# A change to a kernel

A Trainium2 kernel in raw Bass. Each change is traced through the code before it is run; then its result is given, and at the end why.

## The inputs

From the reference program:

~~~python
D_MODEL = 2048
BATCH = 1
SEQ = 256
DEPTH = 1
CHUNK = 64
N_MIXERS = 4
CONV_KERNEL = 31
LN_EPS = 1e-5
RWKV_HEAD_DIM = 64
RWKV_HEADS = D_MODEL // RWKV_HEAD_DIM
DECAY_LORA = 96
AAA_LORA = 96
GATE_LORA = 256
GN_EPS = 64e-5
SHORT_KERNEL = 3
FOX_HEAD_DIM = 128
FOX_HEADS = D_MODEL // FOX_HEAD_DIM
Q_BLOCK = 128
D_FF = 4 * D_MODEL
RMS_EPS = 1e-6
D_MIX = D_MODEL
D_POOL = D_MIX // 2
POOL_WINDOWS = (2, 4, 8, 16)
N_POOL_GROUPS = len(POOL_WINDOWS)
POOL_GROUP = D_POOL // N_POOL_GROUPS
D_ATTN = D_MIX - D_POOL
N_HEADS = 8
HEAD_DIM = D_ATTN // N_HEADS
IDX_HEADS = 16
IDX_DIM = 64
INDEXER_SCALE = (IDX_HEADS * IDX_DIM) ** -0.5
MAX_TOPK = 256
N_BUCKETS = 32
MAX_DISTANCE = 128
PEER_HEADS = 8
PEER_KEYS = 128
N_EXPERTS = PEER_KEYS * PEER_KEYS
PEER_QDIM = 256
PEER_HALF = PEER_QDIM // 2
PEER_TOPK = 16
PEER_CHUNK = 128
ALPHA = (2 * DEPTH) ** 0.25
BETA = (8 * DEPTH) ** -0.25
NEG_INF = -1e30
D_IN = sum(SPLIT_SIZES)
_drawn_inputs = setup_inputs
def setup_inputs(seed=0):
    out = dict(first_inputs(seed))
    for name, value in second_inputs(seed + 1).items():
        if name != "x":
            out[name + "_2"] = value
    return out
def setup_inputs(seed=0):
    import zlib
    import numpy as np
    out = dict(_drawn_inputs(seed))
    spreads = {}
    factors = {'norm1_g': 3.041,
     'cc_b_in': 3.117,
     'cc_ln_g': 2.944,
     'cc_ln_b': 3.298,
     'ln2_b_2': 2.79,
     'norm2_g': 3.358,
     'cc_dw_b': 3.354,
     'cc_b_out': 3.996}
    for name, (base, spread) in spreads.items():
        noise = np.random.default_rng([zlib.crc32(name.encode()), seed]).standard_normal(out[name].shape)
        drawn = base * np.exp(spread * noise) if base else spread * noise
        out[name] = __import__('jax').numpy.asarray(drawn.astype(out[name].dtype))
    for name, factor in factors.items():
        out[name] = (out[name] * factor).astype(out[name].dtype)
    return out
~~~

## The kernel

This version passes the check below. Parts that the changes do not touch are left out, as marked.

~~~python
from contextlib import ExitStack
import concourse.bass as bass
from concourse import mybir
F32 = mybir.dt.float32
F32R = mybir.dt.float32r
U32 = mybir.dt.uint32
ACT = mybir.ActivationFunctionType
ALU = mybir.AluOpType
AX = mybir.AxisListType.X
P = 128
TOK = 256
NT = TOK // P
D = 2048
KT = D // P
# ... lines 15 to 22 left out
HEADS = 8
# ... lines 24 to 43 left out
G_IN, G_OUT, G_MLP, G_PROJ, G_MIX, G_QRY, G_END = 0, 8, 12, 44, 54, 58, 62
# ... lines 45 to 58 left out
CHUNKS = ((0, 2), (2, 4), (4, 8), (8, 12), (12, 16))
C_ID, C_ONE, C_IOTA, C_CAUSAL, C_CNT, C_HOT, C_ALPHA, C_END = 0, 128, 256, 384, 896, 1920, 2304, 2432
V_N1, V_N2, V_FIN, V_BV, V_BG, V_DWB, V_LNG, V_LNB, V_BOUT, V_L1G, V_L1B, V_PSC, V_END = (
# ... lines 62 to 65 left out
def build(nc, a, out):
    with ExitStack() as ctx:
# ... lines 68 to 77 left out
        X = at("X", o_x, [P, KT, TOK])
# ... lines 79 to 83 left out
        raw = at("raw", o_raw, [P, 4, 4, 512])
# ... lines 85 to 88 left out
        VT = at("VT", o, [P, V_END]); o += V_END * 4
# ... lines 90 to 92 left out
        rstd = at("rstd", o, [P, TOK]); o += TOK * 4
# ... lines 94 to 124 left out
        score = at("score", o_z + 59 * KB + 256, [P, TOK])
# ... lines 126 to 136 left out
        qh = at("qh", o_z, [P, KT // 2, TOK])
# ... lines 138 to 219 left out
        bank = [psum(f"bank{m}") for m in range(4)]
        misc = [psum(f"misc{m}") for m in range(4)]
        x_banks = misc + bank[1:4] + bank[0:1]
        scratch = nc.dram_tensor("bias_rows", [HEADS * P * 384], F32).ap()
# ... lines 224 to 227 left out
        sub_used = sem("sub_used")
        bank_done = sems(*[f"bank_done{m}" for m in range(4)])
        bank_free = sems(*[f"bank_free{m}" for m in range(4)])
# ... lines 231 to 236 left out
        rbB_ok, brow_ps, brow_ok, brow_out = sems("rbB_ok", "brow_ps", "brow_ok", "brow_out")
        conv_step, dve_step, diag_ok, taps_ps = sems("conv_step", "dve_step", "diag_ok", "taps_ps")
        rsq_ok, hidh_ok, hid_ok = sems("rsq_ok", "hidh_ok", "hid_ok")
        NORMS = ("rms1", "lnc", "rms2", "rms3", "ln1")
        n_mean, n_meansb, n_cent, n_sq, n_var, n_eps, n_root, n_out, n_hi, n_op = (
            {n: sem(f"{n}_{what}") for n in NORMS if n[0] == "l" or what in ("out", "hi", "op")
             or n != "rms1" and what in ("mean", "sq", "eps", "root")}
# ... lines 244 to 246 left out
        wt_in, wt2_ok, poolw_in, BT_in, tail_ps, tail_ok = sems("wt_in", "wt2_ok", "poolw_in", "BT_in", "tail_ps", "tail_ok")
        pooled_ok, pool_ps, pm_ok, pm_hi, mix_op = sems("pooled_ok", "pool_ps", "pm_ok", "pm_hi", "mix_op")
        idx_ps, idx_rel, idx_acc = sems("idx_ps", "idx_rel", "idx_acc")
        v_ps, v_ok, lg_ps, lg_ok, cen_ok, exp_ok, prob_ok = sems(
            "v_ps", "v_ok", "lg_ps", "lg_ok", "cen_ok", "exp_ok", "prob_ok")
        pT_ps, pT_ok, att_ps, att_hi, att_lo = sems("pT_ps", "pT_ok", "att_ps", "att_hi", "att_lo")
        subk_in, subT_ps, subT_ok, hn_ps, hn_ok = sems("subk_in", "subT_ps", "subT_ok", "hn_ps", "hn_ok")
        key_ps, key_ok, gcen_ok, gexp_ok, eid_ok = sems(
            "key_ps", "key_ok", "gcen_ok", "gexp_ok", "eid_ok")
        row_in = sems(*[f"row_in{j}" for j in range(RING)])
        row_used, ering_ok, gelu_ok, coef_ok = sems("row_used", "ering_ok", "gelu_ok", "coef_ok")
# ... lines 258 to 263 stand in the diff
            "vhi_ok", "vlo_ok", "ghi_ok", "glo_ok", "piece_used", "vring_ok")
        v_in = part_in + [subk_in]
        alpha_ps, rest_ok, mixed_ok = sems("alpha_ps", "rest_ok", "mixed_ok")
        gb_in, var_ok, rt_ok, y_ok, y_out = sems("gb_in", "var_ok", "rt_ok", "y_ok", "y_out")
        wq_t_in, wq_z_in = poolw_in, wt_in
        turned_ps, turned_ok, pe_dot_ps, pe_dot_ok = cst2_in, brow_out, rows_in, consts_in
        TURNED_PS, TURNED_OK, PE_DOT_PS, PE_DOT_OK = 16, 16, 32, 16 * 11
        rowT = at("rowT", o_t, [P, 2, D])
        turn_banks = (bank[0], bank[1], bank[3], misc[0])
        def pe_dot(n):
            return (bank[2], misc[1], misc[2], misc[3])[(n + 3) % 4][:, 0:P]
# ... lines 275 to 296 left out
        def _(sp):
            def conv_chunk(c, g):
                for half in range(2):
                    sp.dma_start(raw[:, c, :, 256 * half:256 * half + 256],
                                 w_conv[bass.ds(g, 1), :, 4 * c:4 * c + 4, half, :]
                                 .rearrange("o p k n -> (o p) k n")).then_inc(raw_in[c], 16)
            def chunk(c, view, g, G):
                sp.wait_ge(lo_done, G * SUBS + (2 * c + 2 - SUBS))
                sp.dma_start(raw[:, c, :, :], view[bass.ds(g, 1), :, 4 * c:4 * c + 4, :]
                             .rearrange("o p k n -> (o p) k n")).then_inc(raw_in[c], 16)
            sp.dma_start(cst[:, 0:C_CAUSAL], a["table"][:, 0:C_CAUSAL]).then_inc(BT_in, 16)
            for c in range(4):
                cols = slice(c * D // 4, (c + 1) * D // 4)
                sp.dma_start(xnat[:, :, cols], a["x"][0].rearrange("(t p) d -> p t d", p=P)[:, :, cols]
# ... lines 311 to 313 left out
            sp.dma_start(cst[:, C_CAUSAL:C_END], a["table"][:, C_CAUSAL:C_END]).then_inc(cst2_in, 16)
            with sp.Fori(1, G_OUT) as g:
                for c in range(4):
                    sp.wait_ge(lo_done, g * SUBS + (2 * c + 2 - SUBS))
                    conv_chunk(c, g)
            with sp.Fori(0, 4) as g:
                for c in range(4):
                    chunk(c, w_co, g, g + G_OUT)
            with sp.Fori(0, 4) as q:
                for part, view in enumerate((w_1, w_2)):
                    with sp.Fori(0, 4) as g:
# ... lines 325 to 327 left out
            for i, g in enumerate(PROJ_ORDER):
                for c in range(4):
                    chunk(c, w_pr, g, G_PROJ + i)
            with sp.Fori(0, 4) as g:
                for c in range(4):
                    chunk(c, w_mx, g, g + G_MIX)
            for c in range(4):
                chunk(c, w_qr, 0, G_QRY)
            sp.wait_ge(n_var["ln1"], 1)
            sp.dma_start(wq_spare[0][:], w_qr[1, :, 0:8, :]).then_inc(wq_t_in, 16)
            for i in range(1, 3):
                sp.dma_start(wq_spare[i][:], w_qr[1, :, 4 + 4 * i:8 + 4 * i, :]).then_inc(wq_z_in, 16)
            for c in range(4):
# ... lines 341 to 347 stand in the diff
            for i in range(1, 3):
                sp.dma_start(wq_spare[i][:], w_qr[3, :, 4 + 4 * i:8 + 4 * i, :]).then_inc(wq_z_in, 16)
            def value_rows(i, slot):
                sp.dma_start(v_raw[:, slot], w_v[i]
                             ).then_inc(v_in[slot], 16)
            def load_gains():
                sp.wait_ge(glo_ok, KEYS // 2)
                for i, name in enumerate(("ln2_g", "ln2_b")):
                    sp.dma_start(gb[i][:], a[name].broadcast_to([P, D])).then_inc(gb_in, 16)
            sp.wait_ge(row_used, RING + TOK // 2 + HALF + 3 * SHARE)
            value_rows(0, 0)
            sp.wait_ge(row_used, RING + NT * SLOTS)
            for i in range(1, V_SLOTS):
                value_rows(i, i)
            for i in range(V_SLOTS, KEYS):
                if i == KEYS - 8:
                    load_gains()
                sp.wait_ge(piece_used, PIECES * (i - V_SLOTS + 3))
                value_rows(i, i % V_SLOTS)
            for t in range(NT):
                for half in range(2):
                    cols = slice(half * D // 2, (half + 1) * D // 2)
                    sp.wait_ge(y_ok, 2 * t + half + 1)
                    sp.dma_start(out[0, t * P:(t + 1) * P, cols], y[:, t, cols]).then_inc(y_out, 16)
            sp.wait_ge(y_out, 2 * 16 * NT)
        @block.gpsimd
        def _(pool):
            def low_weights(first, end):
                with pool.Fori(first, end) as G:
                    for s in range(SUBS):
                        pool.wait_ge(hi_done, G * SUBS + (s + 1))
                        nc.gpsimd.tensor_tensor(w_lo[:, s % 4], raw[:, s // 2, 2 * (s % 2):2 * (s % 2) + 2, :],
                                                w_hi[:, s % 4].bitcast(F32), ALU.subtract).then_inc(lo_done, 1)
            def centred_and_summed():
                pool.wait_ge(n_meansb["lnc"], 1)
                for first, end in ((0, 4), (4, 8), (8, 12), (12, 14)):
# ... lines 384 to 420 left out
            for t in range(NT):
                pool.wait_ge(bank_done[3], G_END if t else G_QRY)
# ... lines 423 to 475 left out
        def _(pe):
            def group(hi, lo, G, ready, base, step, order, hooks, both=None):
                for s in range(SUBS):
# ... lines 479 to 482 left out
                    for m in range(4):
                        if s == 0:
                            pe.wait_ge(bank_free[m], G + 1)
# ... lines 486 to 498 left out
                        if s == SUBS - 1:
                            last.then_inc(bank_done[m], 1)
                    if s < SUBS - 1:
                        last.then_inc(sub_used, 1)
# ... lines 503 to 510 left out
            for m in range(4):
                pe.sem_inc(bank_free[m], 1)
# ... lines 513 to 517 left out
            def turn_taps():
                pe.wait_ge(rows_in, 32)
                pe.wait_ge(n_out["rms1"], KT)
# ... lines 521 to 529 left out
            pe.wait_ge(BT_in, 16)
# ... lines 531 to 557 left out
            groups(A_hi, A_lo, G_IN, 1, n_op["rms1"], order=swap,
                   hooks={3: bias_rows(0, 3), 4: bias_rows(3, 6), 5: bias_rows(6, HEADS), 6: turn_taps})
            pe.wait_ge(vt_ok, 2)
            def taps(g, n=PE_TAPS, shifted=False):
                pe.wait_ge(brow_ok, HEADS)
                pe.wait_ge(diag_ok, g * (2 * PE_TAPS) + 2 * n)
                for i in range(2):
                    pe.wait_ge(bank_free[2 + i], g + 2)
# ... lines 566 to 572 left out
            def first_tiles():
                pe.wait_ge(zsum_ok, 1)
                nc.tensor.matmul(misc[2][:, TOK:2 * TOK], ones, rstd[:], start=True, stop=True).then_inc(n_mean["lnc"], 1)
            with pe.Fori(1, 7) as g:
                group(A_hi, A_lo, g, n_op["rms1"], 0, 1, swap, {1: lambda: taps(g - 1)})
            group(A_hi, A_lo, 7, n_op["rms1"], 0, 1, swap, {1: lambda: taps(6), 2: first_tiles})
# ... lines 579 to 582 left out
            for m in range(2):
                pe.wait_ge(bank_free[m], 9)
# ... lines 585 to 622 left out
            def tail_columns():
                pe.wait_ge(wt_in, 64)
                pe.wait_ge(n_out["rms3"], 2 * KT)
# ... lines 626 to 687 left out
            def second_logits():
                pe.wait_ge(lg_ok, HEADS)
# ... lines 690 to 692 left out
            def probs_of_block_1():
                pe.wait_ge(v_ok, 2)
                pe.wait_ge(lg_ok, 2 * HEADS)
# ... lines 696 to 714 left out
            def first_sum():
                pe.wait_ge(sum_ok, SHIFT_TILES)
                nc.tensor.matmul(misc[0][:, 0:TOK], ones, mix_sum[:], start=True, stop=True).then_inc(n_mean["ln1"], 1)
            groups(A_hi, A_lo, G_MIX, 3, mix_op, both=A)
            groups(A_hi, A_lo, G_MIX + 3, 1, mix_op, hooks={2: first_sum}, both=A)
            def rest_sum(m):
                pe.wait_ge(bank_free[m], G_QRY + 1)
                return nc.tensor.matmul(misc[2][:, 0:TOK], ones, X[:, SHIFT_TILES + m, :], start=(m == 0), stop=(m == 3))
            def rest_squares(m):
                pe.wait_ge(n_sq["ln1"], 3 + m + 1)
# ... lines 725 to 729 left out
            for m in range(1, 4):
                last = rest_sum(m)
                if m == 3:
                    last.then_inc(n_mean["ln1"], 1)
                rest_squares(m - 1)
            rest_squares(3).then_inc(n_var["ln1"], 1)
# ... lines 736 to 740 left out
            def tokens_turned(first):
                for r in range(first, first + 4):
                    if r >= 4:
                        pe.wait_ge(key_ok, SCORED.index((r % 2, 2 + (r - 4) // 2)) + 1)
                    for i in range(4):
                        t, k = r // 4, 4 * (r % 4) + i
                        last = nc.tensor.transpose(misc[r % 4][:, i * P:(i + 1) * P], X[:, k, t * P:(t + 1) * P], ident)
                    last.then_inc(hn_ps, 1)
            def score(dst, t, first, n):
                for i in range(first, first + n):
# ... lines 751 to 763 stand in the diff
            def key_scores(g):
                def work():
                    pe.wait_ge(bank_free[3], G_QRY + g + 2)
                    pe.wait_ge(hn_ok, 4)
                    if g != 2:
                        pe.wait_ge(key_ok, SCORED.index((1, g - 2) if g == 3 else (1, 0, 1)) + 1)
# ... lines 770 to 788 stand in the diff
                        hooks[s]()
                    if g % 2 == 0:
                        pe.wait_ge(raw_in[s // 2], (G_QRY + 10) * 16)
                    elif s == 0:
                        pe.wait_ge(wq_t_in, 16 + 16 * (g // 2 + 1))
                    elif s == 4:
                        pe.wait_ge(wq_z_in, 64 + 32 * (g // 2 + 1))
                    for m in range(4):
                        if s == 0:
                            pe.wait_ge(bank_free[m], G_QRY + g + 1)
                        for k in range(2):
                            kt = 2 * s + k
                            last = nc.tensor.matmul(bank[m][:, 0:TOK],
                                                    query_weight(g, kt)[:, m * P:(m + 1) * P],
# ... lines 803 to 815 stand in the diff
                queries(g, {2: key_scores(g - 1)})
            key_scores(3)()
            tokens_turned(4)
            pe.sem_inc(quad_ps, 2)
            pe.sem_inc(piece_used, 2 * PIECES)
            def turn_keys(t):
                pe.wait_ge(eid_ok, CHOSEN.index((t, 3)) + 1)
# ... lines 823 to 825 left out
            acc = ((bank[0], bank[1], misc[0]), (bank[2], bank[3], misc[1]))
# ... lines 827 to 835 left out
            def part_tokens(q):
                for c in range(4):
                    pe.wait_ge(hn_ok, 9 + max(4 * q + c - 1, 0))
                    nc.tensor.matmul((bank[2], misc[1])[c % 2][:], pick[:, q, :], hnat[:, 1, 512 * c:512 * c + 512],
                                     start=True, stop=True).then_inc(hn_ps, 1)
            def to_parts(src, at_col, n):
                pe.wait_ge(half_ok, n)
                for q in range(PARTS):
                    last = nc.tensor.matmul(bank[3][:, at_col + q * HALF:at_col + (q + 1) * HALF], pick[:, q, :], src,
# ... lines 845 to 884 left out
            for m in range(4):
                pe.wait_ge(bank_free[m], G_END + 1)
# ... lines 887 to 942 left out
        def _(act):
            def round_sub(G, s, raw_count):
                act.wait_ge(raw_in[s // 2], raw_count)
                if s >= 4:
                    act.wait_ge(sub_used, G * 7 + (s - 3))
                elif s == 3:
                    if not (isinstance(G, int) and G == 0):
                        act.wait_ge(bank_done[3], G)
                elif not (isinstance(G, int) and G == 0):
                    act.wait_ge(sub_used, G * 7 + (s - 2))
                nc.scalar.copy(w_hi[:, s % 4], raw[:, s // 2, 2 * (s % 2):2 * (s % 2) + 2, :]).then_inc(hi_done, 1)
# ... lines 954 to 963 left out
            def squares(n, src, first, end):
                nc.scalar.activation(T[:, first:end, :], src[:, first:end, :], ACT.Square).then_inc(n_sq[n], 1)
# ... lines 966 to 972 left out
            def take_root(n):
                act.wait_ge(n_eps[n], 1)
                nc.scalar.activation(root[:], rstd[:], ACT.Sqrt).then_inc(n_root[n], 1)
            def rms_tiles(n, g, base):
                for m in range(4):
                    k = 4 * g + m
                    act.wait_ge(n_out[n], k + 1)
                    nc.scalar.copy(A_hi[:, k, :], T[:, k, :]).then_inc(n_hi[n], 1)
                    if base + k >= 4:
                        act.wait_ge(ssq_ok, base + k - 3)
                    nc.scalar.activation(xsq[:, m, :], X[:, k, :], ACT.Square).then_inc(n_sq[n], 1)
# ... lines 984 to 1002 left out
            for r in range(8):
                if r == 3:
                    act.wait_ge(vt_ps, 1)
                    nc.scalar.copy(VT[:], bank[0][:, 0:V_END]).then_inc(vt_ok, 1)
# ... lines 1007 to 1015 left out
            def tap_diagonals(g, taps):
                for i in range(2):
                    for j in taps:
                        nc.scalar.activation(diag[:, i, j, :], ident, ACT.Copy,
                                             scale=dwT[:, bass.ds(2 * g + i, 1), j:j + 1].rearrange("p o j -> p (o j)")
                                             ).then_inc(diag_ok, 1)
            def sigmoids(g):
                for i in range(2):
# ... lines 1024 to 1026 left out
                    nc.scalar.activation(sig[:, i, :], bank[i][:, 0:TOK], ACT.Sigmoid,
                                         bias=VT[:, bass.ds(V_BG + i + 2 * g, 1)]).then_inc(bank_free[i], 1)
# ... lines 1029 to 1038 left out
            def bias_rows_out(first, end):
                for h in range(first, end):
                    act.wait_ge(brow_ps, h + 1)
                    nc.scalar.copy(brow[:, h, :], misc[h % 3][:, 0:384]).then_inc(brow_ok, 1)
# ... lines 1043 to 1051 left out
            act.wait_ge(brow_ok, HEADS)
# ... lines 1053 to 1078 left out
            for c, (first, end) in enumerate(CHUNKS):
                act.wait_ge(n_out["lnc"], c + 1)
                for k in range(first, end):
                    nc.scalar.activation(T[:, k, :], Z[:, k, :], ACT.Silu, bias=VT[:, V_LNB + k:V_LNB + k + 1],
                                         scale=VT[:, V_LNG + k:V_LNG + k + 1]).then_inc(silu_ok, 1)
                act.wait_ge(silu_ok, end)
                nc.scalar.copy(B_hi[:, first:end, :], T[:, first:end, :]).then_inc(n_hi["lnc"], 1)
# ... lines 1086 to 1096 left out
            def fold_banks(G):
                for m in range(4):
                    act.wait_ge(bank_done[m], G + 1)
                    act.sem_inc(passed, 1)
                    nc.scalar.copy(fold[:, m, :], bank[m][:, TOK:2 * TOK]).then_inc(fold_ok, 1)
            def mlp_in(q):
                for g in range(4):
# ... lines 1104 to 1106 left out
                    for m in range(4):
                        act.wait_ge(bank_free[m], G + 2)
# ... lines 1109 to 1131 left out
            def small_weights():
                take_root("rms3")
                act.wait_ge(n_op["rms3"], KT)
# ... lines 1135 to 1139 left out
            def mixer_tables():
                act.dma_start(poolw[:], a["pool_w"][0].rearrange("g (c p) n -> p g c n", p=P)).then_inc(poolw_in, 16)
                for h in range(HEADS):
                    first = h * P * 384 + P - 1
                    act.dma_start(BT[:, h, :], scratch[first:first + P * 383].rearrange("(p x) -> p x", x=383)[:, 0:TOK]
                                  ).then_inc(BT_in, 16)
# ... lines 1146 to 1148 left out
            def tail():
                act.wait_ge(tail_ps, 1)
                nc.scalar.copy(kw[:], misc[0][0:IDX_DIM + IDX_HEADS, 0:TOK]).then_inc(tail_ok, 1)
                round_sub(G_PROJ + 2, 3, landed(G_PROJ + 2))
                act.wait_ge(tail_ps, 2)
                act.wait_ge(n_op["rms3"], KT)
                nc.scalar.copy(kidx[:], misc[2][:, 0:TOK]).then_inc(tail_ok, 1)
# ... lines 1156 to 1161 left out
            def pool_scaled():
                for g in range(4):
                    act.wait_ge(pool_ps, g + 1)
                    for o in range(2):
                        nc.scalar.mul(proj[:, 2 * g + o, :], misc[g][:, o * TOK:(o + 1) * TOK],
                                      VT[:, V_PSC + 2 * g + o:V_PSC + 2 * g + o + 1]).then_inc(pm_ok, 1)
# ... lines 1168 to 1170 left out
            def values(i):
                for kb in range(NT):
                    act.wait_ge(v_ps, 2 * i + kb + 1)
                    nc.scalar.copy(vnat[:, kb, 512 * i:512 * i + 512], misc[2 + kb][:]).then_inc(v_ok, 1)
# ... lines 1175 to 1191 left out
            act.wait_ge(bank_done[3], G_MIX)
            for p in range(2):
                act.wait_ge(pm_ok, 4 * p + 4)
                nc.scalar.copy(A_hi[:, 4 * p:4 * p + 4, :], proj[:, 4 * p:4 * p + 4, :]).then_inc(pm_hi, 1)
            values(1)
            for n, (b, i) in enumerate(((1, 0), (0, 0), (1, 1), (0, 1))):
                act.wait_ge(att_ps, n + 1)
                nc.scalar.copy(A_hi[:, 8 + 4 * i:12 + 4 * i, b * P:(b + 1) * P],
                               misc[n][:].rearrange("p (i q) -> p i q", i=4)).then_inc(att_hi, 1)
            load_table(ACT.Sqrt, 3)
            with act.Fori(G_MIX, G_QRY - 1) as G:
                ahead(G, landed(G), landed(G + 1))
            act.dma_start(subk[:], a["peer_subkeys"][0].rearrange("i k d -> k i d")).then_inc(subk_in, 16)
            for s in range(3, SUBS):
                round_sub(G_QRY - 1, s, landed(G_QRY - 1))
                if s == 4:
                    first_mean("ln1", misc[0][:, 0:TOK], misc[0][:, TOK:2 * TOK])
                if s > 4:
                    act.wait_ge(n_cent["ln1"], s - 4)
                    squares("ln1", X, 4 * (s - 5), 4 * (s - 4))
            for m in range(4):
                act.wait_ge(bank_free[m], G_QRY + 1)
                squares("ln1", X, SHIFT_TILES + m, SHIFT_TILES + m + 1)
            rest_of_mean("ln1", misc[2][:, 0:TOK], shift)
            take_root("ln1")
            def query_out(g, m):
                act.wait_ge(bank_done[m], G_QRY + g + 1)
                nc.scalar.copy(qh[:, 4 * (g % 2) + m, :], bank[m][:, 0:TOK]).then_inc(bank_free[m], 1)
# ... lines 1220 to 1229 stand in the diff
                    scores(misc[2 * (g % 2) + t], t, 4 * g, 4)
            def tokens_out(first):
# ... lines 1232 to 1246 stand in the diff
                for m in range(4):
                    query_out(g, m)
            group_scores(3)
            tokens_out(4)
            def hot_quad(t, r, h):
                q, first = 2 * r + (h + 32 * t), 8 * r + 4 * h
                act.wait_ge(quad_ps, q + 1)
                act.sem_inc(passed, 1)
                for k in range(2):
                    for i in range(4):
                        nc.scalar.activation(hot[:, h, k, i, :], cst[:, C_IOTA:C_IOTA + KEYS], ACT.Abs,
                                             bias=neg_key[:, k, bass.ds(first + i, 1)]).then_inc(oh_ok, 1)
                act.wait_ge(oh_ok, 13 * q + 8)
                act.sem_inc(passed, 1)
                nc.scalar.activation(hot[:, h], hot[:, h], ACT.Relu, bias=cst[:, C_IOTA + 1:C_IOTA + 2], scale=-2.0
# ... lines 1262 to 1264 left out
                for i in range(4):
                    nc.scalar.activation(hot[:, h, 0, i, :], hot[:, h, 0, i, :], ACT.Copy,
                                         scale=coefT[:, t, bass.ds(first + i, 1)]).then_inc(oh_ok, 1)
            def weights_out(t, q, r, h):
                act.wait_ge(quad_ps, 2 * r + (h + 8 * q + 32 * t + 3))
                act.sem_inc(passed, 1)
                nc.scalar.copy(wmat[:, t * PARTS + q, :, bass.ds(8 * r + 4 * h, 4)].rearrange("p i n -> p n i"),
# ... lines 1272 to 1280 left out
            def weigh(t, first, end):
                act.wait_ge(row_used, RING + SLOTS * t + end)
                nc.scalar.activation(gelu[:, t, first:end], dots[:, t, first:end], ACT.Gelu).then_inc(gelu_ok, 1)
            def part_gelu(q):
                weigh(1, HALF + q * SHARE, HALF + (q + 1) * SHARE)
            def part_coefT(q):
                act.wait_ge(coefT_ps, 2 + q)
                nc.scalar.copy(coefT[:, 1, q * PART:(q + 1) * PART], misc[2][:, 0:PART]).then_inc(coefT_ok, 1)
            def part_tokens_out(q):
                for c in range(4):
                    act.wait_ge(hn_ps, 8 + 4 * q + c + 1)
                    nc.scalar.copy(hpart[q % 2][:, 512 * c:512 * c + 512], (bank[2], misc[1])[c % 2][:]).then_inc(hn_ok, 1)
            def keys_out(t):
                act.wait_ge(keyT_ps, t + 1)
                nc.scalar.mul(neg_key[:], misc[t][:, 0:2 * P].rearrange("p (s n) -> p s n", s=2), -1.0).then_inc(key_neg_ok, 1)
                if t:
                    nc.scalar.copy(keyT[:], misc[t][:, 0:2 * P].rearrange("p (s n) -> p s n", s=2)).then_inc(keyT_ok, 1)
# ... lines 1298 to 1301 left out
            def value_high(i, cols):
# ... lines 1303 to 1305 left out
                nc.scalar.copy(v_hi[i % 2][:, cols], v_raw[:, i % V_SLOTS, cols]).then_inc(vhi_ok, 1)
            def weights_high(i):
                act.wait_ge(piece_used, PIECES * i + 3)
                nc.scalar.copy(g_hi[:, i % 2].rearrange("p t (q n) -> p (t q) n", q=PARTS), wmat[:, :, i, :]).then_inc(ghi_ok, 1)
            def row_turned_out(n):
                if n >= 2:
                    act.wait_ge(pe_dot_ps, PE_DOT_PS + n - 1)
                for c in range(4):
                    act.wait_ge(turned_ps, TURNED_PS + 4 * n + c + 1)
                    nc.scalar.copy(rowT[:, n % 2, 512 * c:512 * c + 512], turn_banks[c][:]).then_inc(turned_ok, 1)
# ... lines 1316 to 1329 left out
            nc.scalar.copy(coefT[:, 0, :], misc[2][:, 0:P]).then_inc(coefT_ok, 1)
# ... lines 1331 to 1372 left out
            nc.scalar.copy(coef[:, 1, :], misc[3][:, 0:P]).then_inc(coefT_ok, 1)
# ... lines 1374 to 1382 left out
        def _(dve):
            step = Steps(dve, dve_step)
            V = nc.vector
            def over_tiles(tile, n):
                return tile.unsqueeze(1).broadcast_to([P, n, tile.shape[1]])
            def normalise(n, src, sums, pair, scaled, low):
                def less_rest(c):
                    first, end = CHUNKS[c]
                    tiles = src[:, first:end, :]
# ... lines 1392 to 1408 left out
            def reciprocal_root(n, ps, eps, done):
                dve.wait_ge(done, 1)
                V.tensor_scalar(rstd[:], ps[:, 0:TOK], eps, None, ALU.add).then_inc(n_eps[n], 1)
                dve.wait_ge(n_root[n], 1)
                step(V.reciprocal(rstd[:], root[:]))
            def low_part(n, c, src, hi, lo):
                first, end = CHUNKS[c]
                dve.wait_ge(n_hi[n], c + 1)
                V.tensor_tensor(lo[:, first:end, :], src[:, first:end, :], hi[:, first:end, :].bitcast(F32), ALU.subtract
                                ).then_inc(n_op[n], (end - first) // 2)
            def rms_tiles(n, g, gain, base):
                for m in range(4):
                    k = 4 * g + m
                    V.tensor_scalar(T[:, k, :], X[:, k, :], VT[:, gain + k:gain + k + 1], None, ALU.mult
                                    ).then_inc(n_out[n], 1)
# ... lines 1424 to 1511 left out
            def conv_scaled(c):
                first, end = CHUNKS[c]
# ... lines 1514 to 1517 left out
            for g in range(4):
# ... lines 1519 to 1524 left out
                for m in range(4):
                    dve.wait_ge(bank_free[m], G_OUT + g + 2)
                rms_tiles("rms2", g, V_N2, 0)
            def folded(q, G, g, late):
                for m in range(4):
                    dve.wait_ge(fold_ok, q * 32 + (16 * late + 4 * g + m + 1))
                    V.tensor_tensor(sq[:, m, :], bank[m][:, 0:TOK], fold[:, m, :], ALU.add).then_inc(bank_free[m], 1)
            def mlp_in(q):
                for g in range(4):
                    G = q * 8 + (G_MLP + g)
                    folded(q, G, g, 0)
                    for m in range(4):
                        dve.wait_ge(relu_ok, q * 16 + (4 * g + m + 1))
                        V.tensor_tensor(sq[:, m, :], relu[:, m, :], relu[:, m, :], ALU.mult).then_inc(rsq_ok, 1)
# ... lines 1539 to 1544 left out
            def mlp_out(q, last=False):
                for g in range(4):
                    G = q * 8 + (G_MLP + 4 + g)
                    folded(q, G, g, 1)
                    for m in range(4):
                        dve.wait_ge(bank_free[m], G + 2)
# ... lines 1551 to 1565 left out
            def read_out(i):
                G, first = G_PROJ + i, 4 * PROJ_ORDER[i]
                for m in range(4):
                    dve.wait_ge(bank_done[m], G + 1)
                    V.tensor_tensor(proj[:, first + m, :], bank[m][:, 0:TOK], rstd[:], ALU.mult
                                    ).then_inc(bank_free[m], 1)
                for m in range(4):
                    dve.wait_ge(bank_free[m], G + 2)
                dve.sem_inc(proj_ok, 4)
            def accumulate(b, heads, fill, before=0):
                nk = P * (b + 1)
                per = 512 // nk
                for i, h in enumerate(heads):
# ... lines 1579 to 1582 left out
                    V.scalar_tensor_tensor(score[:, 0:nk], misc[n % 4][:, (i % per) * nk:(i % per + 1) * nk],
                                           widx[:, b, h:h + 1], score[:, 0:nk] if before + i else causal(b),
                                           ALU.mult, ALU.add).then_inc(idx_acc, 1)
# ... lines 1586 to 1600 left out
            for k in range(KT):
                V.scalar_tensor_tensor(X[:, k, :], X[:, k, :], VT[:, V_FIN + k:V_FIN + k + 1], misc[3][:, 0:TOK],
                                       ALU.mult, ALU.mult).then_inc(n_out["rms3"], 1)
# ... lines 1604 to 1606 left out
            V.tensor_scalar(widx[:], misc[1][:, 0:TOK].rearrange("p (t n) -> p t n", t=NT)[:, :, IDX_DIM:IDX_DIM + IDX_HEADS],
                            IDX_SCALE, None, ALU.mult).then_inc(tail_ok, 1)
# ... lines 1609 to 1640 left out
            def softmax_in(b, fills):
                nk, l = P * (b + 1), L[b][:]
                per = 512 // nk
                for h in range(HEADS):
                    dve.wait_ge(lg_ps, fills + h // per + 1)
                    V.scalar_tensor_tensor(L[b][:, h, :], misc[h // per][:, (h % per) * nk:(h % per + 1) * nk],
                                           P ** -0.5, BT[:, h, TOK - nk:TOK], ALU.mult, ALU.add).then_inc(lg_ok, 1)
                dve.wait_ge(lg_ok, HEADS * (NT - b))
# ... lines 1649 to 1659 left out
            dve.wait_ge(BT_in, 16 * HEADS + 16)
# ... lines 1661 to 1680 left out
            for g in range(3):
                for m in range(4):
                    dve.wait_ge(bank_done[m], g + (G_MIX + 1))
                    xk = X[:, 4 * g + m, :]
                    step(V.scalar_tensor_tensor(xk, xk, ALPHA, bank[m][:, TOK:2 * TOK], ALU.mult, ALU.add))
                    V.tensor_tensor(xk, bank[m][:, 0:TOK], xk, ALU.add).then_inc(bank_free[m], 1)
                for m in range(4):
                    k = 4 * g + m
                    dve.wait_ge(bank_free[m], g + (G_MIX + 2))
                    if k:
                        dve.wait_ge(sum_ok, k)
                    V.tensor_tensor(mix_sum[:] if k == SHIFT_TILES - 1 else running, X[:, k, :], running, ALU.add
                                    ).then_inc(sum_ok, 1)
            dve.wait_ge(n_meansb["ln1"], 1)
            for p in range(3):
                V.tensor_tensor(X[:, 4 * p:4 * p + 4, :], X[:, 4 * p:4 * p + 4, :], over_tiles(minus_mean, 4), ALU.add
                                ).then_inc(n_cent["ln1"], 1)
            step(V.scalar_tensor_tensor(X[:, SHIFT_TILES:KT, :], X[:, SHIFT_TILES:KT, :], ALPHA, over_tiles(minus_mean, 4),
                                        ALU.mult, ALU.add))
            dve.wait_ge(sum_ok, SHIFT_TILES)
            pairs = misc[3][:].rearrange("p (k t) -> p k t", k=2)
            for k in range(0, SHIFT_TILES, 2):
                dve.wait_ge(n_sq["ln1"], k // 4 + 1)
# ... lines 1704 to 1707 left out
                    step(V.tensor_tensor(pairs, two, pairs, ALU.add))
                else:
                    V.tensor_tensor(T[:, 0:2, :], two, pairs, ALU.add).then_inc(sum_ok, 1)
            for m in range(4):
                xk = X[:, SHIFT_TILES + m, :]
                dve.wait_ge(bank_done[m], G_QRY)
                step(V.tensor_tensor(xk, bank[m][:, TOK:2 * TOK], xk, ALU.add))
# ... lines 1715 to 1724 stand in the diff
                    step(V.max(vals(i)[:, 0:8], src(i)), hold=i == n - 1)
                for i in range(n):
                    step(V.max_index(where(i)[:, 0:8], vals(i)[:, 0:8], src(i)), hold=False)
                    step(V.match_replace(wk(i), vals(i)[:, 0:8], src(i), TAKEN), hold=i == n - 1)
                for i in range(n):
                    step(V.max(vals(i)[:, 8:16], wk(i)), hold=i == n - 1)
                for i in range(n):
                    step(V.max_index(where(i)[:, 8:16], vals(i)[:, 8:16], wk(i)), hold=i == n - 1)
            def choose(t, g, *head):
# ... lines 1734 to 1753 left out
                for s in range(2):
                    oh = onehot[:, s, 0:16 * n].rearrange("p (h k) i -> p h k i", h=n)
                    step(V.tensor_tensor(oh, oh, pf[:, :, s, :].unsqueeze(2).broadcast_to(four), ALU.mult), hold=s)
                mine = slice(16 * first, 16 * (first + n))
                step(V.tensor_reduce(eijs[:, t, :, mine], onehot[:, :, 0:16 * n, :], AX, ALU.add))
                step(V.scalar_tensor_tensor(eidf[:, 0:16 * n], eijs[:, t, 0, mine], float(KEYS), eijs[:, t, 1, mine],
                                            ALU.mult, ALU.add))
# ... lines 1761 to 1794 left out
            def part_dots(q, first, n):
                dve.wait_ge(hn_ok, 9 + 4 * (q + 1))
                for i in range(q * SHARE + first, q * SHARE + first + n):
                    N = SLOTS + HALF + i
                    dve.wait_ge(row_in[i % RING], 16 * (N // RING) + 16)
                    V.tensor_tensor_reduce(out=part_row[PART_ROWS[i]], in0=part_row[PART_ROWS[i]], in1=hpart[q % 2][:],
                                           scale=1.0, scalar=0.0, op0=ALU.mult, op1=ALU.add,
                                           accum_out=dots[:, 1, HALF + i:HALF + i + 1]).then_inc(row_used, 1)
            def membership():
# ... lines 1804 to 1807 left out
                V.tensor_scalar(rest[:], hnat[:, :, DENSE:D], ALPHA, None, ALU.mult).then_inc(rest_ok, 1)
# ... lines 1809 to 1825 left out
            def one_hots(r):
                for h in range(2):
# ... lines 1828 to 1832 left out
                    for i in range(4):
                        V.tensor_scalar(hot[:, h, 0, i, :], iota,
                                        keyT[:, 0, bass.ds(8 * r + (4 * h + i), 1)],
                                        coefT[:, 1, bass.ds(8 * r + (4 * h + i), 1)],
                                        ALU.is_equal, ALU.mult).then_inc(oh_ok, 1)
            def coefficients(t, n):
                dve.wait_ge(gelu_ok, t + 1)
                V.tensor_tensor(coef[:, t, 0:n], gelu[:, t, 0:n], gate[:, t, 0:n], ALU.mult).then_inc(coef_ok, 1)
            def part_coefficients(q):
# ... lines 1842 to 1844 left out
                V.tensor_tensor(part_coef[:, HALF:SLOTS].rearrange("p (b s) -> p b s", b=PARTS), part_gate[:, q],
                                gelu[:, 1, mine].unsqueeze(1).broadcast_to([P, PARTS, SHARE]), ALU.mult).then_inc(coef_ok, 1)
# ... lines 1847 to 1855 left out
            def gathered(n):
# ... lines 1857 to 1859 left out
                V.scalar_tensor_tensor(rest[:, t, :], vrow[j], coef[:, t, n % SLOTS:n % SLOTS + 1],
                                       rest[:, t, :], ALU.mult, ALU.add).then_inc(row_used, 1)
# ... lines 1862 to 2002 left out
~~~

## The check

Each version is built for the chip and then run in the instruction-level simulator with its race detector on. The run must end, and the outputs must be finite and agree with the reference within bounds. A version can fail by a data race, a semaphore race, a deadlock, NaN or inf, wrong values, a read of memory that it has not written, or a refusal by the build. The simulator fills memory that was never written with NaN and refuses most reads of bytes that still belong to an earlier tile. The race detector takes semaphore waits and drains, with what follows from them, as order. Queue order serves between TensorE's matmuls and transposes, except in the row-tile case below; on another engine it does not order a compute instruction's write after an earlier compute instruction's read, whatever the distance. It also counts as data races, when nothing orders them, two engines on one PSUM bank and 32-partition quadrant, reads included; two matmuls from different row tiles of one tiling mode into one bank and quadrant; and two Pool instructions in which different Q7 cores both read or both write the same 16 partitions, the cores being counted from each operand's start partition. A wait on an engine's compute instruction covers its earlier compute instructions. Most reads of SBUF or PSUM bytes last written under another tensor's name are refused, padding included.

## Change 1, to the kernel above

~~~diff
--- before.py
+++ after.py
@@ -258,6 +258,8 @@
         keyT_ps, keyT_ok, coefT_ps, coefT_ok, oh_ok, quad_ps, mat_ok = sems(
             "keyT_ps", "keyT_ok", "coefT_ps", "coefT_ok", "oh_ok", "quad_ps", "mat_ok")
         key_neg_ok = sem("key_neg_ok")
+        fq_ps, fq_ok, ln1_scaled = rbB_ok, n_out["rms1"], BT_in
+        FQ_PS, FQ_OK, LN1_SCALED = 1, KT, 16 * (1 + HEADS)
         zsum_ok = sem("zsum_ok")
         half_ok, half_ps = n_hi["ln1"], n_op["ln1"]
         vhi_ok, vlo_ok, ghi_ok, glo_ok, piece_used, vring_ok = sems(
@@ -341,7 +343,7 @@
                 if c < 3:
                     sp.wait_ge(sub_used, G_QRY * 7 + (2 * c + 2))
                 else:
-                    sp.wait_ge(bank_done[3], G_QRY + 1)
+                    sp.wait_ge(bank_done[1], G_QRY + 1)
                 sp.dma_start(raw[:, c, :, :], w_qr[2, :, 4 * c:4 * c + 4, :]).then_inc(raw_in[c], 16)
             sp.wait_ge(bank_done[3], G_QRY + 2)
             sp.dma_start(wq_spare[0][:], w_qr[3, :, 0:8, :]).then_inc(wq_t_in, 16)
@@ -751,13 +753,17 @@
                     last = nc.tensor.matmul(dst[:, (i - first) * P:(i - first + 1) * P], qh[:, i % 8, t * P:(t + 1) * P],
                                             subT[:, i % 2, :], start=True, stop=True)
                 last.then_inc(key_ps, 1)
-            def first_head():
+            def first_head(t):
+                if t == 0:
+                    pe.wait_ge(subT_ok, 1)
+                    pe.wait_ge(fq_ok, FQ_OK + 2)
+                else:
+                    pe.wait_ge(bank_free[2], G_QRY + 2)
+                    pe.wait_ge(bank_free[3], G_QRY + 2)
+                score(misc[t], t, 0, 2)
+            def second_head():
+                pe.wait_ge(bank_free[0], G_QRY + 2)
                 pe.wait_ge(bank_free[1], G_QRY + 2)
-                pe.wait_ge(subT_ok, 1)
-                for t in range(NT):
-                    score(misc[t], t, 0, 2)
-            def second_head():
-                pe.wait_ge(bank_free[3], G_QRY + 2)
                 pe.wait_ge(hn_ok, 4)
                 for t in range(NT):
                     score(misc[2 + t], t, 2, 2)
@@ -770,19 +776,28 @@
                     for t in range(NT):
                         score(misc[2 * (g % 2) + t], t, 4 * g, 4)
                 return work
-            def first_queries(*tiles):
-                for m in tiles:
-                    pe.wait_ge(bank_free[m], G_QRY + 1)
+            def head_0_queries(t):
+                banks = (bank[0], bank[1]) if t == 0 else (bank[2], bank[3])
+                for m in range(2):
+                    pe.wait_ge(bank_free[2 * t + m], G_QRY + 1)
                 for k in range(KT):
-                    pe.wait_ge(n_out["ln1"], 2 * (k // 2) + 2)
+                    if t and k == 4:
+                        first_head(0)
+                    pe.wait_ge(n_out["ln1"], k + 1)
                     pe.wait_ge(raw_in[k // 4], (G_QRY + 9) * 16)
-                    for m in tiles:
-                        last = nc.tensor.matmul(bank[m][:, 0:TOK], raw[:, k // 4, k % 4, m * P:(m + 1) * P], X[:, k, :],
-                                                start=(k == 0), stop=(k == KT - 1))
-                        if m == 3 and k % 2 and k < KT - 1:
-                            last.then_inc(sub_used, 1)
+                    for m in range(2):
+                        last = nc.tensor.matmul(banks[m][:, 0:P], raw[:, k // 4, k % 4, m * P:(m + 1) * P],
+                                                X[:, k, t * P:(t + 1) * P], start=(k == 0), stop=(k == KT - 1))
                         if k == KT - 1:
-                            last.then_inc(bank_done[m], 1)
+                            last.then_inc(bank_done[2 + m] if t else fq_ps, 1)
+            def head_1_queries(m):
+                pe.wait_ge(fq_ok, FQ_OK + m + 1)
+                for k in range(KT):
+                    last = nc.tensor.matmul(bank[m][:, 0:TOK], raw[:, k // 4, k % 4, (2 + m) * P:(3 + m) * P], X[:, k, :],
+                                            start=(k == 0), stop=(k == KT - 1))
+                    if m == 1 and k % 2 and k < KT - 1:
+                        last.then_inc(sub_used, 1)
+                last.then_inc(bank_done[m], 1)
             def queries(g, hooks):
                 for s in range(SUBS):
                     if s in hooks:
@@ -803,13 +818,14 @@
                                                     X[:, kt, :], start=(kt == 0), stop=(kt == KT - 1))
                         if s == SUBS - 1:
                             last.then_inc(bank_done[m], 1)
-            first_queries(0, 1)
             subkeys_turned()
-            first_head()
-            first_queries(2)
+            head_0_queries(0)
+            head_0_queries(1)
+            first_head(1)
+            head_1_queries(0)
             pe.wait_ge(key_ok, SCORED.index((1, 0, 0)) + 1)
             tokens_turned(0)
-            first_queries(3)
+            head_1_queries(1)
             second_head()
             queries(1, {})
             for g in range(2, 4):
@@ -1220,10 +1236,20 @@
             def scores(src, t, first, n):
                 nc.scalar.copy(s_sc[t][:, first:first + n, :], src[:, 0:n * P].rearrange("p (i k) -> p i k", i=n)
                                ).then_inc(key_ok, 1)
-            def head_scores(h):
-                for t in range(NT):
+            def head_scores(h, *tiles):
+                for t in tiles:
                     act.wait_ge(key_ps, SCORED.index((t, 0, h)) + 1)
                     scores(misc[2 * h + t], t, 2 * h, 2)
+            def head_0_out(t, m):
+                if t == 0:
+                    act.wait_ge(fq_ps, FQ_PS + m + 1)
+                else:
+                    act.wait_ge(bank_done[2 + m], G_QRY + 1)
+                nc.scalar.copy(qh[:, m, t * P:(t + 1) * P], bank[2 * t + m][:, 0:P]
+                               ).then_inc(bank_free[2 + m] if t else fq_ok, 1)
+            def head_1_out(m):
+                act.wait_ge(bank_done[m], G_QRY + 1)
+                nc.scalar.copy(qh[:, 2 + m, :], bank[m][:, 0:TOK]).then_inc(bank_free[m], 1)
             def group_scores(g):
                 for t in range(NT):
                     act.wait_ge(key_ps, SCORED.index((t, g)) + 1)
@@ -1232,15 +1258,23 @@
                 for r in range(first, first + 4):
                     act.wait_ge(hn_ps, r + 1)
                     nc.scalar.copy(hnat[:, r // 4, 512 * (r % 4):512 * (r % 4) + 512], misc[r % 4][:]).then_inc(hn_ok, 1)
-            query_out(0, 0)
-            query_out(0, 1)
+            for c, (first, end) in enumerate(CHUNKS):
+                act.wait_ge(ln1_scaled, LN1_SCALED + c + 1)
+                for k in range(first, end):
+                    nc.scalar.activation(X[:, k, :], X[:, k, :], ACT.Identity, bias=VT[:, V_L1B + k:V_L1B + k + 1],
+                                         scale=VT[:, V_L1G + k:V_L1G + k + 1]).then_inc(n_out["ln1"], 1)
             act.wait_ge(subT_ps, 1)
             nc.scalar.copy(subT[:], misc[3][:, 0:2 * P].rearrange("p (i k) -> p i k", i=2)).then_inc(subT_ok, 1)
-            head_scores(0)
-            query_out(0, 2)
+            for m in range(2):
+                head_0_out(0, m)
+            head_scores(0, 0)
+            for m in range(2):
+                head_0_out(1, m)
+            head_scores(0, 1)
+            head_1_out(0)
             tokens_out(0)
-            query_out(0, 3)
-            head_scores(1)
+            head_1_out(1)
+            head_scores(1, 0, 1)
             for g in range(1, 4):
                 if g > 1:
                     group_scores(g - 1)
@@ -1715,10 +1749,8 @@
                 V.tensor_tensor(xk, bank[m][:, 0:TOK], xk, ALU.add).then_inc(bank_free[m], 1)
             def mix_scaled(c):
                 first, end = CHUNKS[c]
-                step(V.tensor_tensor(X[:, first:end, :], X[:, first:end, :], over_tiles(rstd[:], end - first), ALU.mult))
-                for k in range(first, end):
-                    V.tensor_scalar(X[:, k, :], X[:, k, :], VT[:, V_L1G + k:V_L1G + k + 1],
-                                    VT[:, V_L1B + k:V_L1B + k + 1], ALU.mult, ALU.add).then_inc(n_out["ln1"], 1)
+                V.tensor_tensor(X[:, first:end, :], X[:, first:end, :], over_tiles(rstd[:], end - first), ALU.mult
+                                ).then_inc(ln1_scaled, 1)
             normalise("ln1", X, misc[1], shift, mix_scaled, lambda c: None)
             def top16(vals, where, src, wk, n):
                 for i in range(n):
~~~

### Trace

1. The diff, hunk by hunk.
- Hunk 1: aliases `fq_ps`=`rbB_ok` (base 1), `fq_ok`=`n_out["rms1"]` (base 16), `ln1_scaled`=`BT_in` (base 144).
- Hunk 2: SP reload of `raw[:, 3]` waits on `bank_done[1]` at 59 in place of `bank_done[3]`.
- Hunk 3: `first_head(t)` scores one token tile into `misc[t]`; `second_head` waits on `bank_free[0]`, `bank_free[1]` at 60.
- Hunk 4: `head_0_queries(t)` fills `bank[2t]`, `bank[2t+1]`, columns 0:128; `head_1_queries(m)` fills `bank[m][:, 0:256]` and carries `sub_used`.
- Hunk 5: new PE order, `subkeys_turned()` first.
- Hunks 6 and 7: ACT copies out `qh`, and ACT now applies the ln1 gain and bias, incrementing `n_out["ln1"]`.
- Hunk 8: DVE `mix_scaled` keeps only the `rstd` multiply and increments `ln1_scaled`.

2. Base of `ln1_scaled`. `BT_in` gets 16 from the `cst` load and 16 × 8 from `mixer_tables`: 144, equal to `LN1_SCALED`. Could a DVE +1 stand in for a DMA count? DVE passes `dve.wait_ge(BT_in, 16 * HEADS + 16)` before `normalise("ln1", ...)`, so its five increments give 145..149 after all DMA counts. ACT waits 145 for c=0, 147 for c=2, 149 for c=4. The Trainium skill (DMA: Bandwidth & Descriptors) asks for a dedicated DMA semaphore that is 0 at first DMA use; the first use is at 0, and no DMA on it follows in the printed lines. The passing code reuses DMA semaphores for engine increments likewise (`turned_ok` on `brow_out`), and the wait at 144 is what orders this one.

3. Bases of `fq_ok` and `fq_ps`. `turn_taps` waits `n_out["rms1"]` at `KT` = 16 on PE, long before; ACT adds 17 and 18. PE waits 18 in `first_head(0)`, 17 and 18 in `head_1_queries`. The rms1 increments and every earlier use of `rbB_ok` are left out, so base 1 cannot be counted. With base 1, the k=15 matmuls give 2 (m=0) and 3 (m=1), the values ACT waits for.

4. ln1 affine on ACT. It computes `X*scale + bias` with per-partition SBUF pointers, the operand form of the Silu line; `VT` was written by ACT at `vt_ok`. It increments once per k, in order, so `pe.wait_ge(n_out["ln1"], k + 1)` covers tile k, for k=0 value 1, k=15 value 16. Does DVE still read `X` after scaling, unordered against ACT? Chunks are disjoint in k, and the rest of `normalise` is left out; its `low` argument does nothing. ACT's own earlier `squares` reads of `X` precede `n_var`, `n_eps`, `n_root` and so the DVE multiply.

5. Counts on banks. Entering this phase `bank_done[m]` = 58 and `bank_free[m]` = 59. Banks 2 and 3: done 59 at the end of `head_0_queries(1)`, free 60 by `head_0_out(1, m)`. Banks 0 and 1: done 59 from `head_1_queries`, free 60 by `head_1_out`. `queries(1)` waits free ≥ 60 on all four, which is met. The rewrite of `bank[0]` waits `fq_ok` 17, of `bank[1]` 18, each the increment of ACT's copy out of that bank, so those reuses are ordered. `sub_used` gets k=1,3,...,13, seven increments, as before.

6. SP reload of `raw`. c=0 waits `sub_used` 408, the k=3 matmul of `head_1_queries(1)`, the last reader of `raw[:, 0]` in PE order; c=2 waits 412 (k=11); c=3 waits `bank_done[1]` 59 (k=15). The Trainium skill (TensorE: Matmul & The Clock Gate) states that matmuls start and end in program order, so earlier readers are covered.

7. Other users of `bank_done[3]`. Pool has `pool.wait_ge(bank_done[3], G_END if t else G_QRY)`: values 58 and 62, whose incrementing instructions are unchanged. SP's wait at 60 still comes from `queries(1)`. Value 59 now arrives earlier, and no printed wait on it remains besides `head_0_out(1, 1)`.

8. Deadlock by hand. PE: `subkeys_turned` (body left out) then `head_0_queries(0)` needs `n_out["ln1"]`; ACT's affine needs only DVE, which needs `n_root`, from PE's earlier `n_var`. ACT then copies `subT`, `head_0_out(0, ·)` after `fq_ps`. PE at t=1, k=4 needs `subT_ok` 1 and `fq_ok` 18, both issued before ACT's `head_scores(0, 0)` wait on `key_ps` 1. ACT then needs `bank_done[2]`, `[3]` 59, which PE gives next. `first_head(1)`, `head_1_queries(0)`, the `key_ok` wait, `tokens_turned(0)`, `head_1_queries(1)`, `second_head` alternate with ACT's list in the same order. The `key_ps` order stays (0,0,0), (1,0,0), (0,0,1), (1,0,1). No cycle appears.

9. `first_head(0)` inside an open accumulation. Its `start=True` matmuls target `misc[0]`, while the open groups sit in `bank[2]` and `bank[3]`; a start clears bits only in its own bank, if each `psum(...)` is a whole bank, which `misc[...][:]` at 512 columns indicates. It reads `qh[:, 0:2, 0:128]`, written before `fq_ok` 18; `first_head(1)` reads columns 128:256 after `bank_free[2]`, `[3]` 60. `second_head` reads `qh[:, 2:4]` after `bank_free[0]`, `[1]` 60.

10. Writes into `misc[0]`, `misc[1]`. `normalise("ln1", X, misc[1], ...)` reads `misc[1]` on DVE. `first_head(1)` follows `n_out["ln1"]` 16, hence `ln1_scaled` 149, the last DVE multiply; a wait on it covers DVE's earlier reads. `tokens_turned(0)` overwrites them after `key_ok` index (1,0,0)+1, and `misc[3]` after `subT_ok`.

11. `subkeys_turned()` moved forward. ACT reads `subT` from `misc[3][:, 0:256]`, so PE writes that bank. It used to follow the wait on `n_out["ln1"]` 16; now it follows `rest_squares(3)`. Who used `misc[3]` last? DVE: `pairs = misc[3][:]`, last read in `V.tensor_tensor(T[:, 0:2, :], two, pairs, ALU.add).then_inc(sum_ok, 1)`. Is it ordered? `rest_sum(m)` has `pe.wait_ge(bank_free[m], G_QRY + 1)`, and value 59 comes from DVE's later `V.tensor_tensor(xk, bank[m][:, 0:TOK], xk, ALU.add).then_inc(bank_free[m], 1)`, which covers the `pairs` read. PE passes it for m=1..3 before `subkeys_turned`. Lines 736 to 740, the function body, are left out, as are `first_mean` and `rest_of_mean`, whose printed operands are `misc[0]`, `misc[2]` and `shift`.

12. Removed waits. DVE's `step(...)` around the multiply goes; the dependent reader is now ACT, behind `ln1_scaled`. DVE no longer increments `n_out["ln1"]`; `top16` works on scores, and its waits are left out. `qh` at `o_z` is first written after `fq_ps`, which follows `n_out["ln1"]` 16 as the old `bank_done` did. SP's `wq_spare` loads after `n_var["ln1"]` are untouched.

13. Weighing. No printed line yields a certain fault: counts agree, bank reuses are closed, and no cycle forms. The riskiest new access is PE's earlier write of `misc[3]`, closed by `pe.wait_ge(bank_free[m], G_QRY + 1)` in `rest_sum`. What remains open is unseen: the base of `rbB_ok`, the body of `subkeys_turned`, and the tail of `normalise`. The forecast is a pass.

Verdict before the run: it passes the check (chance of passing: 70 in 100).

### Result

The version passed the check. It also gave the right result on a Trainium2 chip.

## Why change 1 passed

A near version failed with a data race:

~~~text
RaceCondition: Single-core race (core 0)
READ(X_49) without proper synchronization with prior op WRITE(X_49) which is DVE instruction #1309, but this READ is only synchronized with DVE instructions through #1308.
Prior Instruction I-18508 : DVE TensorTensor out=[dt.float32@X_49_set+512:[[4096, 128], [1, 512]]] in=[dt.float32@X_49_set+512:[[4096, 128], [1, 512]], dt.float32@shift_92_set:[[512, 128], [0, 2], [1, 256]]] op=AluOpType.add  update:S[dve_step]++1
[cut]
~~~

From that version to this one:

~~~diff
--- before.py
+++ after.py
@@ -260,5 +260,5 @@
         key_neg_ok = sem("key_neg_ok")
         fq_ps, fq_ok, ln1_scaled = rbB_ok, n_out["rms1"], BT_in
-        FQ_PS, FQ_OK, LN1_SCALED = 1, KT, 32
+        FQ_PS, FQ_OK, LN1_SCALED = 1, KT, 16 * (1 + HEADS)
         zsum_ok = sem("zsum_ok")
         half_ok, half_ps = n_hi["ln1"], n_op["ln1"]
~~~

The weak point is `ln1_scaled`, an alias of the DMA semaphore `BT_in`. The code fixes its base: 16 from the `cst[:, 0:C_CAUSAL]` load plus 16 × 8 from `mixer_tables` is 144, and DVE passes `dve.wait_ge(BT_in, 16 * HEADS + 16)` before `normalise("ln1", ...)`. With `LN1_SCALED = 16 * (1 + HEADS)`, `act.wait_ge(ln1_scaled, LN1_SCALED + c + 1)` asks for 145 to 149. Only the five `mix_scaled` multiplies supply those values, so ScalarE touches a chunk of `X` after DVE has scaled it; a wait on that multiply also covers DVE's earlier writes.

The near version set the base to 32. Its waits, 33 to 37, were already met by the DMA counts and ordered nothing. The message names the write I-18508, a DVE add of `shift` into `X` at offset 512, length 512. At 256 elements a tile that is tiles 2 and 3, `CHUNKS[1]`, likely `less_rest(1)`, whose body is left out. The reader is cut from the message; it is likely the `ACT.Identity` activation on tile 2, whose order to DVE, through #1308, likely came from the `n_eps` wait in `take_root("ln1")`. The near version on a chip: not run.

The rule, from the code: on a reused semaphore that is only ever incremented, a wait orders its engine after the new increments only if its value exceeds the sum of all earlier increments.

The trace in hindsight. The forecast was right. Step 2 decided it: `BT_in` counted to 144, waits 145 to 149 met by DVE alone. Step 13 ranked PE's earlier write of `misc[3]` as riskiest, while the near version broke at the base that step 2 had closed. Resting on left-out lines: step 2 (the call of `mixer_tables`, and the calls of `mix_scaled` inside `normalise`), step 3 (bases of `rbB_ok` and `n_out["rms1"]`), steps 4 and 10 (the body of `normalise`), steps 8 and 11 (the body of `subkeys_turned`, its bank inferred from ACT's read), step 9 (whole-bank `psum`), step 12 (the waits of `top16`). The pass settles these doubts for the check, and the chip run gave the right result.

To carry over. When a change reuses an existing semaphore under a new name with a base constant, add up every earlier increment, here 16 for each DMA, and confirm that the base equals that total and that the new incrementing engine is already ordered after it, for example by its own wait or through a chain of other engines' waits.
